# A change to a kernel

A Trainium2 kernel in Tile. Each change is traced through the code before it is run; then its result is given, and at the end why.

## The inputs

From the reference program:

~~~python
D_MODEL = 1024
BATCH = 1
SEQ = 1024
DEPTH = 1
CTX_LEN = 256
GRID_W = 64
W_LRU = 1024
LRU_HEADS = 16
LRU_HEAD_DIM = W_LRU // LRU_HEADS
CONV_W = 4
LRU_C = 8.0
W_FFT = 512
FFT_GROUPS = 4
FFT_GROUP_DIM = W_FFT // FFT_GROUPS
W_POOL = 512
POOL_WINDOWS = (2, 4, 8, 16)
POOL_GROUPS = len(POOL_WINDOWS)
POOL_GROUP_DIM = W_POOL // POOL_GROUPS
N_BRANCH = 3
IN_COLS = 2 * W_LRU + 2 * W_FFT + 2 * W_POOL + N_BRANCH * D_MODEL
SPLIT_POINTS = tuple(int(v) for v in np.cumsum([W_LRU, W_LRU, W_FFT, W_FFT, W_POOL, W_POOL]))
RMS_EPS = 1e-6
POS_BASE = 10000.0
kernel_name = "hybrid_rglru_fourier_pool_dit"
_first_inputs = setup_inputs
_narrow_inputs = setup_inputs
~~~

The reference program's inputs, by name, type and shape:

~~~text
x: float32 [1, 1024, 1024]
c: float32 [1, 1024]
ctx: float32 [1, 256, 1024]
c_ctx: float32 [1024]
norm_g: float32 [1, 1024]
ada_w: float32 [1, 1024, 3072]
ada_b: float32 [1, 3072]
w_in: float32 [1, 1024, 7168]
conv_w: float32 [1, 4, 1024]
conv_b: float32 [1, 1024]
lru_wa: float32 [1, 2, 16, 64, 64]
lru_ba: float32 [1, 2, 1024]
lru_wx: float32 [1, 2, 16, 64, 64]
lru_bx: float32 [1, 2, 1024]
lru_lam: float32 [1, 2, 1024]
fft_w: float32 [1, 4, 128, 128]
pool_w: float32 [1, 4, 128, 128]
pool_scale: float32 [1, 512]
proj_a: float32 [1, 1024, 1024]
proj_b: float32 [1, 512, 1024]
proj_c: float32 [1, 512, 1024]
w_out: float32 [1, 1024, 1024]
final_g: float32 [1024]
~~~

## The kernel

This version passes the check below. Parts that the changes do not touch are left out, as marked.

~~~python
from contextlib import ExitStack
import concourse.bass as bass
import concourse.tile as tile
from concourse import mybir
from concourse._compat import with_exitstack
F32 = mybir.dt.float32
F32R = mybir.dt.float32r
AF = mybir.ActivationFunctionType
ALU = mybir.AluOpType
D = 1024
T = 1024
TC = 256
NK = 8
HALF = 512
EPS = 1e-6
WINS = (2, 4, 8, 16)
O_NG, O_AB, O_CW, O_CB, O_BA, O_BX, O_LAM, O_PS = 0, 8, 32, 64, 72, 88, 104, 120
N_SMALL = 124
B_ULRU, B_ZLRU, B_UF, B_ZF, B_UP, B_ZP, B_G = 0, 8, 16, 20, 24, 28, 32
@with_exitstack
def tile_hybrid_mixer(
# ... lines 22 to 41 left out
    k_row: bass.AP,
    k_col: bass.AP,
    out: bass.AP,
    dbg=None,
):
# ... lines 47 to 69 stand in the diff
        return pacc.tile([128, 1024], F32, tag="acc", name=name)
# ... lines 71 to 79 stand in the diff
    def f(t):
        return t.bitcast(F32)
    def act(o, i, func=AF.Identity, **kw):
        S.activation(out=o, in_=i, func=func, **kw)
    def tt(o, a, b, op):
        V.tensor_tensor(o, a, b, op=op)
    def stt(o, a, s, b, op0, op1, **kw):
        V.scalar_tensor_tensor(o, a, s, b, op0=op0, op1=op1, **kw)
    def dump(name, ap):
        if dbg is not None and name in dbg:
            SP.dma_start(out=dbg[name], in_=ap)
    def split(hi, lo, src, eng="act", low="dve"):
        if eng == "act":
            S.copy(hi, src)
        elif eng == "pool":
            G.tensor_scalar(hi, src, 1.0, 0.0, op0=ALU.mult, op1=ALU.add)
        else:
            V.tensor_copy(hi, src)
        (G if low == "pool" else V).tensor_tensor(lo, src, f(hi), op=ALU.subtract)
    class Weight:
# ... lines 100 to 107 left out
        def low(self, eng):
            eng.tensor_tensor(self.lo, self.raw, f(self.hi), op=ALU.subtract)
            self.raw = None
        def ready(self, eng="act", low="dve"):
            if self.raw is not None:
                self.mk()
                split(self.hi, self.lo, self.raw, eng, low)
                self.raw = None
            return self
    class Queue:
# ... lines 118 to 120 left out
        def load(self, n):
            while len(self.made) < min(n, len(self.items)):
                key, src, shape, two = self.items[len(self.made)]
                self.made.append((key, Weight(key, src, shape, two)))
        def start(self):
            self.load(self.AHEAD)
        def get(self, key):
            for k, w in self.made:
                if k == key:
                    return w
            raise KeyError(key)
        def take(self, key, eng="act", ahead=1, low="dve"):
            assert self.items[self.pos][0] == key, (key, self.items[self.pos][0])
            self.load(self.pos + 1 + max(self.AHEAD, ahead))
            w = self.made[self.pos][1].ready(eng, low)
            for n in range(ahead):
                if self.pos + 1 + n < len(self.made):
                    self.made[self.pos + 1 + n][1].ready(eng, low)
            self.made[self.pos] = (key, None)
            self.pos += 1
            return w
    def mm3(o, pairs, first=True, last=True):
        n = len(pairs)
        for i, (wh, wl, xh, xl) in enumerate(pairs):
            PE.matmul(out=o, lhsT=wl, rhs=xh, start=first and i == 0, stop=False)
            PE.matmul(out=o, lhsT=wh, rhs=xl, start=False, stop=False)
            PE.matmul(out=o, lhsT=wh, rhs=xh, start=False, stop=last and i == n - 1)
    sml = const.tile([128, N_SMALL], F32, name="sml")
# ... lines 149 to 157 left out
    c8 = sc[:, 48:64]
    c4 = sc[:, 64:80]
    tmp = [sc[:, 80 + 16 * i:96 + 16 * i] for i in range(4)]
    rss = sc[:, 144:160]
    ht = {}
    ch = [None] * 2
    cl = [None] * 2
    def hs(k, h):
        return ht[k, h][:, 0:HALF], ht[k, h][:, HALF:T]
    def proj_half(o, w, h, ks=range(NK), **kw):
        mm3(o[:, h * HALF:(h + 1) * HALF],
            [(w.hi[:, k, :], w.lo[:, k, :]) + hs(k, h) for k in ks], **kw)
# ... lines 170 to 172 left out
    def item(key):
# ... lines 174 to 177 left out
        n = int(key[-1])
        if key[:-1] == "bd":
            return key, bdw[n], (128, 4, 128), True
        if key[:-1] == "pa":
            return key, pa[n], KK, False
# ... lines 183 to 190 stand in the diff
    with tc.manual_schedule():
        later = []
        def flush():
            todo = later[:]
            later.clear()
            for t in todo:
                t()
# ... lines 198 to 201 left out
        act(rss[:, 0:1], eps, AF.Exp)
        SP.dma_start(out=sml, in_=small)
        SP.dma_start(out=edge, in_=k_edge)
        SP.dma_start(out=pos, in_=k_pos)
        xt = [f4(f"x{k}") for k in range(NK)]
# ... lines 207 to 215 stand in the diff
        SP.dma_start(out=sb[0], in_=cc[0:1, :].to_broadcast([128, 1024]))
        load_ada(0)
        wt["u0"] = Weight("wu0", in_block(B_ULRU))
        load_ada(1)
        wt["z0"] = Weight("wz0", in_block(B_ZLRU))
        load_ada(2)
# ... lines 222 to 228 stand in the diff
            v = xt[k][:, h0 * HALF:h1 * HALF].rearrange("p (r c) -> p r c", c=64)
            m = (h1 - h0) * n
            if k < 4:
                e = pos[:, k * 16 + h0 * n:k * 16 + h1 * n].unsqueeze(2).to_broadcast([128, m, 64])
# ... lines 233 to 241 stand in the diff
        def warm_up(n):
            for _ in range(n):
                PE.matmul(out=pre_ps[:, 0:512], lhsT=warm[:, 0:128], rhs=warm, start=True, stop=True)
        def rstd_part(vs, pss):
            for v, ps in zip(vs, pss):
                act(v, ps, AF.Ln, scale=1.0 / D, bias=eps)
            for v in vs:
                act(v, v, AF.Exp, scale=-0.5)
        def dot_v(t, v, dst):
# ... lines 251 to 264 left out
        def xr(k, sl, eng):
            eng.tensor_tensor(xt[k][:, sl], xt[k][:, sl], rstd[:, sl], op=ALU.mult)
        def h_hi(k):
            sc_, sh_ = gsc[0][:, k:k + 1], shc[0][:, k:k + 1]
            for h in range(2):
                act(hs(k, h)[0], xt[k][:, H[h]], bias=sh_, scale=sc_)
            for h in range(2):
                act(xt[k][:, H[h]], xt[k][:, H[h]], bias=sh_, scale=sc_)
        def h_lo(k, eng):
# ... lines 274 to 286 stand in the diff
        def ctx_dot(m, eng):
            k, is_sh = m // 2, m % 2
            eng(ada_t.pop(k if is_sh else 8 + k), 1, (shc if is_sh else gsc)[1][:, k:k + 1])
        lam = sml[:, O_LAM:O_LAM + 16]
        t0, t1, t2, t3 = tmp
# ... lines 292 to 310 left out
        ps = [sm("ss0"), sm("ss1")]
# ... lines 312 to 333 left out
        V.tensor_copy(wt["u0"].mk(), wt["u0"].raw)
# ... lines 335 to 344 left out
        fix(1, 0)
        xr(1, FULL, V)
        xr(2, FULL, G)
        wt["z1"].ready("pool", "pool")
# ... lines 349 to 355 stand in the diff
        mod(2)
        h_lo(1, V)
        wave(1, ("u0", "z0"))
# ... lines 359 to 370 stand in the diff
            new_h(k)
            h_hi(k)
            if k < NK - 1:
                mod(k + 1)
# ... lines 375 to 394 left out
        psc = sm("ssc")
        rc = rstd[:, 0:TC]
        sq = junkg[0]
        def ctx_square():
            for i in range(2):
                act(junkg[i], cx[i].rearrange("p k t -> p (k t)"), AF.Square)
            G.tensor_tensor(sq, sq, junkg[1], op=ALU.add)
            for n in (2 * TC, TC):
                G.tensor_tensor(sq[:, 0:n], sq[:, 0:n], sq[:, n:2 * n], op=ALU.add)
        def ctx_sum():
            PE.matmul(out=psc[:, 0:TC], lhsT=ones, rhs=sq[:, 0:TC], start=True, stop=True)
        def ctx_scale(k):
            fix(k, 1)
            v = cx[k // 4][:, k % 4, :]
            stt(v, v, gsc[1][:, k:k + 1], rc, ALU.mult, ALU.mult)
            act(ch[k // 4][:, k % 4, :], v, bias=shc[1][:, k:k + 1])
        def ctx_low(k):
            v = cx[k // 4][:, k % 4, :]
            stt(cl[k // 4][:, k % 4, :], v, shc[1][:, k:k + 1], f(ch[k // 4])[:, k % 4, :], ALU.add, ALU.subtract)
        A = {}
        def preload(func):
            act(rss[:, 0:1], eps, func)
        def U(j, eng="pool", low="dve"):
            w = wt[f"u{j}"] = queue.take(f"u{j}", eng, 2, low)
            pacc_t[f"u{j}"] = acc(f"u{j}")
            for h in range(2):
                proj_half(pacc_t[f"u{j}"], w, h)
        def C(j):
            w = wt.pop(f"u{j}")
            o = pacc_t[f"c{j}"] = sm(f"c{j}")
            mm3(o[:, 0:TC], [(w.hi[:, k, :], w.lo[:, k, :], ch[k // 4][:, k % 4, :], cl[k // 4][:, k % 4, :])
                             for k in range(NK)])
        def Z(j, eng="pool"):
            w = queue.take(f"z{j}", eng)
            pacc_t[f"z{j}"] = acc(f"z{j}")
# ... lines 430 to 566 stand in the diff
            stt(t, t, 1.0, sbg, ALU.mult, ALU.mult, accum_out=gtc[:, d:d + 1])
            tt(gtc[:, d:d + 1], gtc[:, d:d + 1], sml[:, O_AB + 16 + d:O_AB + 17 + d], ALU.add)
        ops = {}
# ... lines 570 to 581 stand in the diff
            tt(a, c, a, ALU.subtract)
            tt(c, c, b, ALU.subtract)
            tt(d, d, c, ALU.subtract)
        def op_split(kk, eng="dve", low="pool"):
            for nm, src in zip(("T3", "T1", "T2", "T4"), quarters.pop(kk)):
# ... lines 587 to 622 stand in the diff
            def prep(self, i):
                x11, x12 = (self.raw[0][:, sl] for sl in H)
                x21, x22 = (self.raw[1][:, sl] for sl in H)
                if i == 0:
# ... lines 627 to 635 left out
                elif i == 4:
                    src = x12
                    G.tensor_tensor(src, src, self.s, op=ALU.subtract)
                elif i == 5:
                    src = x21
# ... lines 641 to 650 stand in the diff
                     for kk in range(4)])
            def evac(self, i):
                ps = self.ps.pop(i)[:, 0:HALF]
                if i < 2:
                    t = self.t[i] = f2(f"c{self.n}_{i}")
# ... lines 656 to 703 stand in the diff
                V.tensor_copy(u[:, 512:513], ue[:, 256:257])
                keep(f"UF{g}", u)
            return [sums, differences, cosines, sines]
        def pool(g, u):
            w = WINS[g]
            hw = w // 2
            st = [u]
# ... lines 711 to 719 stand in the diff
                return go
            def tail():
                cur = st[-1]
                sf = p1.tile([128, 16], F32, tag="t1", name=f"sf{g}")
# ... lines 724 to 731 left out
                if hw > 1:
                    ro = 15 + sum(x // 2 - 1 for x in WINS[:g])
                    tt(q[:, T - hw + 1:T], sf[:, 1:hw], edge[:, ro:ro + hw - 1], ALU.mult)
                    tt(q[:, T - hw + 1:T], q[:, T - hw + 1:T], u[:, T - hw + 1:T], ALU.subtract)
# ... lines 736 to 750 stand in the diff
                pairs.append(Pair(len(pairs), *todo[len(pairs)]))
            return pairs[n]
        def prep_to(n):
            nonlocal done
# ... lines 755 to 784 stand in the diff
        def y_split(j):
            yh[j], yl[j] = r4(f"yh{j}"), r4(f"yl{j}")
            split(yh[j], yl[j], yf[j])
# ... lines 788 to 803 stand in the diff
                if i == 0:
                    queue2.start()
                if i == 3:
                    queue2.get("pa0").ready()
                for j in ((0,), (1, 2), (3,), (4,), (5,))[i - 2] if i > 1 else ():
                    y_split(j)
# ... lines 810 to 823 stand in the diff
                    mm3(o[:, H[h]], [(w.hi[:, k, :], w.lo[:, k, :], yh[k][:, H[h]], yl[k][:, H[h]]) for k in ks],
                        first=0 in ks, last=NK - 1 in ks)
            flush()
            tt(g, g, o, ALU.mult)
        tabs = {}
        TW = (774, 1024, 512)
        def load_tabs():
            off = 0
            for n, wd in enumerate(TW):
                lo = f4(f"tf{n}", (128, wd))
                SP.dma_start(out=lo, in_=k_tab[:, off:off + wd])
                tabs[n] = lo
                off += wd
# ... lines 837 to 843 stand in the diff
                n, sl = 0, slice(b * 258, (b + 1) * 258)
            elif cls < 3:
                n, sl = 1, slice((cls - 1) * 512 + b * 256, (cls - 1) * 512 + (b + 1) * 256)
            else:
                n, sl = 2, slice(b * 256, (b + 1) * 256)
# ... lines 849 to 855 left out
        def group_dft():
            cg, fw = pq["cg"], pq["fw"]
            pq["h"], pq["l"] = [], []
            for n in range(2):
                ps = sm(f"pq{n}")
                PE.matmul(out=ps, lhsT=cg[:, n * 128:(n + 1) * 128], rhs=fw, start=True, stop=True)
                hi, lo = r2(f"pqh{n}"), r2(f"pql{n}")
# ... lines 863 to 866 left out
        def load_fold(g):
            w = fetch(f"UF{g}", f4(f"fo{g}"))
            fh, fl = r4(f"fh{g}"), r4(f"fl{g}")
            ex = p1.tile([128, 2, 128], F32R, tag="t1", name=f"ex{g}")
# ... lines 871 to 875 left out
        def S1(g):
            fh, fl, ex = ff.pop(("f", g))
            o, o2 = acc(f"s1_{g}"), sm(f"s1e_{g}")
            for b in range(8):
                n = b // 4
                ph, pl = pq["h"][n][:, g * 128:(g + 1) * 128], pq["l"][n][:, g * 128:(g + 1) * 128]
                sl = slice(b * 128, (b + 1) * 128)
# ... lines 883 to 885 left out
            ah, al = r4(f"ah{g}"), r4(f"al{g}")
            split(ah, al, o)
            xe = p1.tile([128, 2, 128], F32R, tag="t1", name=f"xe{g}")
            split(xe[:, 0, :], xe[:, 1, :], o2[:, 0:128])
# ... lines 890 to 902 stand in the diff
                    prs.append((ah[:, sl], al[:, sl]) + table(cls, b))
                if cls == 0:
# ... lines 905 to 913 stand in the diff
            cv = c[:, 0:512].rearrange("p (k e) -> p k e", e=2)
            tt(cv, cv, sv, ALU.add)
            z = fetch(f"ZF{g}", f4(f"zf{g}"))
            tt(y[:, 0:512], y[:, 0:512], z[:, 0:512], ALU.mult)
# ... lines 918 to 920 left out
        def load_poolw():
            raw = f4("pwf", (128, 512))
# ... lines 923 to 925 left out
        def load_pool(g):
# ... lines 927 to 929 left out
        def MP(g):
            ph, pl = ff.pop(("p", g))
            o = acc(f"mp{g}")
            sl = slice(g * 128, (g + 1) * 128)
# ... lines 934 to 944 left out
        group_dft()
        split_tabs()
        load_poolw()
        load_fold(0)
# ... lines 949 to 956 stand in the diff
                sl = slice(h * HALF, (h + 1) * HALF)
                mm3(o[:, sl], [(w.hi[:, g0 + g, :], w.lo[:, g0 + g, :], ys[g][0][:, sl],
                                ys[g][1][:, sl]) for g in range(4)])
        gtb = f4("gtb")
# ... lines 961 to 964 left out
        def gate_row(h):
            ps = sm(f"gt{h}")
            PE.matmul(out=ps, lhsT=ones, rhs=diag[h].rearrange("p d c -> p (d c)"), start=True, stop=True)
            S.copy(gtb[:, H[h]], ps)
        ident = p1.tile([128, 128], F32, tag="t1", name="ident")
        SP.dma_start(out=ident, in_=k_mat[:, 128:256])
# ... lines 971 to 997 left out
                gate_row(d - 4)
            if d > 4:
                load_wo(d - 5)
        mh, ml = [None] * 8, [None] * 8
# ... lines 1002 to 1008 stand in the diff
            woh[k], wol[k] = r4(f"woh{k}"), r4(f"wol{k}")
            split(woh[k], wol[k], raw, "act", "pool")
        for d in range(8):
            if d < 6:
# ... lines 1013 to 1022 left out
            g2, m = gates.pop((2, d)), macc[d]
            tt(g2, g2, o, ALU.mult)
            tt(m, m, g2, ALU.add)
        msplit(7)
        dump("m2", f(ml[7]))
        fgt = f4("fgt")
        SP.dma_start(out=fgt, in_=fg.to_broadcast([128, 1024]))
        colt = f2("colt")
# ... lines 1031 to 1037 stand in the diff
                SP.dma_start(out=er[r * 64:(r + 1) * 64, :],
                             in_=k_row[2 * i + r:2 * i + r + 1, :].to_broadcast([64, 512]))
            G.tensor_tensor(xp[i][:, 0:512], xp[i][:, 0:512], er, op=ALU.add)
            G.tensor_tensor(xp[i][:, 512:1024], xp[i][:, 512:1024], colt, op=ALU.add)
        for i in range(3):
            load_res(i)
        po = {}
        def WO(i, ks, first, last):
            if first:
                po[i] = acc(f"o{i}")
            for h in range(2):
                sl = slice(h * HALF, (h + 1) * HALF)
                mm3(po[i][:, sl], [(mh[k][:, i * 128:(i + 1) * 128], ml[k][:, i * 128:(i + 1) * 128],
                                    woh[k][:, sl], wol[k][:, sl]) for k in ks], first=first, last=last)
        def finish(i):
# ... lines 1053 to 1056 left out
            for h in range(2):
                sl = slice(h * HALF, (h + 1) * HALF)
# ... lines 1059 to 1064 left out
            for h in range(2):
                sl = slice(h * HALF, (h + 1) * HALF)
# ... lines 1067 to 1122 left out
    th = lambda k: 2 * np.pi * ((t * k[None, :]) % 1024) / 1024
    ke, ko = 2 * np.arange(256), 2 * np.arange(256) + 1
    ke0 = 2 * np.arange(258)
    ce = np.cos(th(ke0))
# ... lines 1127 to 1129 left out
    co, se, so = np.cos(th(ko)), np.sin(th(ke)), np.sin(th(ko))
# ... lines 1131 to 1144 left out
    bd = np.zeros((8, 128, 4, 128), np.float32)
# ... lines 1146 to 1171 left out
def kernel(**inputs):
# ... lines 1173 to 1176 left out
    for name, a in zip(_NAMES, _layout(inputs)):
        arrays[f"in_{name}"] = a
        args.append(nc.dram_tensor(f"in_{name}", a.shape, mybir.dt.from_np(a.dtype), kind="ExternalInput").ap())
    args.append(nc.dram_tensor("out", (T, D), F32, kind="ExternalOutput").ap())
# ... lines 1181 to 1184 left out
~~~

## The check

Each version is built for the chip and then run in the instruction-level simulator with its race detector on. The run must end, and the outputs must be finite and agree with the reference within bounds. A version can fail by a data race, a semaphore race, a deadlock, NaN or inf, wrong values, a read of memory that it has not written, or a refusal by the build. The simulator fills memory that was never written with NaN and refuses most reads of bytes that still belong to an earlier tile. Tile gives a tile its slot at its first write; tiles of one tag take their slots in the order in which the code first writes them, while other ready work may be reordered; a deadlock over slots is found when the kernel is built.

## Change 1, to the kernel above

~~~diff
--- before.py
+++ after.py
@@ -47,23 +47,18 @@
     nc = tc.nc
     V, S, G, PE, SP = nc.vector, nc.scalar, nc.gpsimd, nc.tensor, nc.sync
     const = ctx.enter_context(tc.tile_pool(name="const", bufs=1))
-    p4 = ctx.enter_context(tc.tile_pool(name="p4", bufs=37))
-    p5 = ctx.enter_context(tc.tile_pool(name="p5", bufs=9))
-    p2 = ctx.enter_context(tc.tile_pool(name="p2", bufs=4))
+    p4 = ctx.enter_context(tc.tile_pool(name="p4", bufs=46))
+    p2 = ctx.enter_context(tc.tile_pool(name="p2", bufs=8))
     p1 = ctx.enter_context(tc.tile_pool(name="p1", bufs=3))
-    pacc = ctx.enter_context(tc.tile_pool(name="pacc", bufs=3, space=bass.MemoryType.PSUM))
+    pacc = ctx.enter_context(tc.tile_pool(name="pacc", bufs=2, space=bass.MemoryType.PSUM))
     pd = ctx.enter_context(tc.tile_pool(name="pd", bufs=1, space=bass.MemoryType.DRAM))
-    psm = ctx.enter_context(tc.tile_pool(name="psm", bufs=2, space=bass.MemoryType.PSUM))
+    psm = ctx.enter_context(tc.tile_pool(name="psm", bufs=4, space=bass.MemoryType.PSUM))
     def f4(name, shape=(128, 1024)):
         return p4.tile(list(shape), F32, tag="t4", name=name)
-    def f5(name, n=1280):
-        return p5.tile([128, n], F32, tag="t5", name=name)
     def f2(name, shape=(128, 512)):
         return p2.tile(list(shape), F32, tag="t2", name=name)
     def r4(name, shape=(128, 1024)):
         return p4.tile(list(shape), F32R, tag="t4", name=name)
-    def r5(name, n=1280):
-        return p5.tile([128, n], F32R, tag="t5", name=name)
     def r2(name, shape=(128, 512)):
         return p2.tile(list(shape), F32R, tag="t2", name=name)
     def acc(name):
@@ -71,9 +66,10 @@
     def sm(name):
         return psm.tile([128, 512], F32, tag="sm", name=name)
     kept = {}
-    def keep(key, t):
-        d = kept[key] = pd.tile([128, 1024], F32, tag="k_" + key, name="k_" + key)
-        SP.dma_start(out=d, in_=t)
+    def keep(key, t, part=slice(0, 1024)):
+        if key not in kept:
+            kept[key] = pd.tile([128, 1024], F32, tag="k_" + key, name="k_" + key)
+        SP.dma_start(out=kept[key][:, part], in_=t)
     def fetch(key, t):
         SP.dma_start(out=t, in_=kept.pop(key))
         return t
@@ -183,8 +179,7 @@
         if key[:-1] == "pb":
             return key, pb[n], KK, False
         return key, pc[n], KK, False
-    seq = ("u1 z2 z3 bd0 z4 g0 bd1 u2 z5 bd2 u3 z6 bd3 u4 z7 bd4 u5 g1 bd5 u6 g2 bd6 u7 g3 bd7 g4 "
-           "g5").split()
+    seq = "u1 z2 z3 u2 u3 u4 u5 u6 u7".split()
     queue = Queue([item(k) for k in seq])
     seq = ("pa0 pa1 pa2 pa3 pa4 pa5 pa6 pa7 pb0 pb1 pb2 pb3 pc0 pc1 pc2 pc3").split()
     queue2 = Queue([item(k) for k in seq])
@@ -207,9 +202,9 @@
         ada_t = {}
         def load_ada(k):
             for n in (8 + k, k):
-                ada_t[n] = f5(f"ada{n}", 1024) if n in (12, 13, 14, 15) else f4(f"ada{n}")
+                ada_t[n] = f4(f"ada{n}")
                 SP.dma_start(out=ada_t[n], in_=ada[n])
-        sb = [f5("sb0", 1024), f5("sb1", 1024)]
+        sb = [f4("sb0"), f4("sb1")]
         wt = {}
         for k in range(NK):
             SP.dma_start(out=xt[k], in_=xT[k])
@@ -222,7 +217,6 @@
         wt["z1"] = Weight("wz1", in_block(B_ZLRU + 1))
         load_ada(3)
         SP.dma_start(out=sb[1], in_=cc[1:2, :].to_broadcast([128, 1024]))
-        load_ada(4)
         cx = []
         def add_pos(k, h0=0, h1=2):
             n = HALF // 64
@@ -233,9 +227,9 @@
             else:
                 e = pos[:, 64 + (k - 4) * 64:64 + (k - 3) * 64].unsqueeze(1).to_broadcast([128, m, 64])
             V.tensor_tensor(v, v, e, op=ALU.add)
-        rstd = f5("rstd", 1024)
+        rstd = f4("rstd")
         junk = p2.tile([128, 1024], mybir.dt.bfloat16, tag="t2", name="junk")
-        junkg = [f5("junkg0", 1024), f5("junkg1", 1024)]
+        junkg = [f4("junkg0"), f4("junkg1")]
         pre_ps = acc("warm")
         H = [slice(0, HALF), slice(HALF, T)]
         FULL = slice(0, T)
@@ -274,13 +268,16 @@
             for h in range(2):
                 hi, lo = hs(k, h)
                 eng.tensor_tensor(lo, xt[k][:, H[h]], f(hi), op=ALU.subtract)
+            keep(f"x{k}", xt[k])
         def wave(k, names):
             for n in range(3):
                 for nm in names:
                     w, o = wt[nm], pacc_t[nm]
                     for h in range(2):
-                        PE.matmul(out=o[:, H[h]], lhsT=(w.lo if n == 1 else w.hi)[:, k, :], rhs=hs(k, h)[n // 2],
+                        PE.matmul(out=bank(o, h), lhsT=(w.lo if n == 1 else w.hi)[:, k, :], rhs=hs(k, h)[n // 2],
                                   start=k == 0 and n == 0, stop=k == NK - 1 and n == 2)
+        def bank(o, h):
+            return o[h] if isinstance(o, list) else o[:, H[h]]
         def new_h(k):
             for h in range(2):
                 ht[k, h] = r4(f"h{k}_{h}")
@@ -349,7 +346,7 @@
         for k in range(3, NK):
             xr(k, FULL, G)
         h_lo(0, V)
-        pacc_t = {"u0": acc("u0"), "z0": acc("z0"), "z1": acc("z1")}
+        pacc_t = {"u0": acc("u0"), "z0": acc("z0"), "z1": [sm("z1a"), sm("z1b")]}
         wave(0, ("u0", "z0"))
         new_h(1)
         h_hi(1)
@@ -359,12 +356,11 @@
         wave(0, ("z1",))
         wave(1, ("z1",))
         act(sb[1], sb[1], AF.Silu)
-        load_ada(5)
         dots = list(range(16))
         for k in range(2, NK):
-            if k + 4 < NK:
-                load_ada(k + 4)
-            if k == 4:
+            if k + 2 < NK:
+                load_ada(k + 2)
+            if k == 6:
                 for i in range(2):
                     cx.append(f4(f"cx{i}", (128, 4, TC)))
                     SP.dma_start(out=cx[i], in_=cT[i])
@@ -430,137 +426,152 @@
             for h in range(2):
                 proj_half(pacc_t[f"z{j}"], w, h)
         def ZA(j):
-            A["sz", j] = f4(f"sz{j}")
-            act(A["sz", j], pacc_t.pop(f"z{j}"), AF.Silu)
-        def conv_center(j, o, ps, n):
-            act(o, ps[:, 0:n], bias=sml[:, O_CB + j:O_CB + j + 1], scale=sml[:, O_CW + 16 + j:O_CW + 17 + j])
-        def conv_taps(j, o, ps, n):
-            cw = lambda i: sml[:, O_CW + i * 8 + j:O_CW + i * 8 + j + 1]
-            stt(o[:, 2:n], ps[:, 0:n - 2], cw(0), o[:, 2:n], ALU.mult, ALU.add)
-            stt(o[:, 1:n], ps[:, 0:n - 1], cw(1), o[:, 1:n], ALU.mult, ALU.add)
-            stt(o[:, 0:n - 1], ps[:, 1:n], cw(3), o[:, 0:n - 1], ALU.mult, ALU.add)
-        def CVL0(j):
-            A["xc", j] = f5(f"xc{j}")
-            conv_center(j, A["xc", j][:, TC:], pacc_t[f"u{j}"], T)
-        def CVL1(j):
-            conv_taps(j, A["xc", j][:, TC:], pacc_t.pop(f"u{j}"), T)
-        def CVL(j):
-            CVL0(j)
-            CVL1(j)
+            z = f4(f"sz{j}")
+            o = pacc_t.pop(f"z{j}")
+            if isinstance(o, list):
+                for h in range(2):
+                    act(z[:, H[h]], o[h], AF.Silu)
+            else:
+                act(z, o, AF.Silu)
+            keep(f"z{j}", z)
+        def conv_center(j, o, u, n):
+            act(o, u[:, 0:n], bias=sml[:, O_CB + j:O_CB + j + 1], scale=sml[:, O_CW + 16 + j:O_CW + 17 + j])
+        def conv_tap(j, o, u, n, i):
+            cw = sml[:, O_CW + i * 8 + j:O_CW + i * 8 + j + 1]
+            if i < 2:
+                stt(o[:, 2 - i:n], u[:, 0:n - 2 + i], cw, o[:, 2 - i:n], ALU.mult, ALU.add)
+            else:
+                stt(o[:, 0:n - 1], u[:, 1:n], cw, o[:, 0:n - 1], ALU.mult, ALU.add)
+        def conv(j, u):
+            xc = A["xc", j] = f4(f"xc{j}")
+            def last():
+                conv_tap(j, xc, u, T, 3)
+                if j % 2:
+                    keep(f"xc{j}", A.pop(("xc", j)))
+            return [lambda: conv_center(j, xc, u, T), lambda: conv_tap(j, xc, u, T, 0),
+                    lambda: conv_tap(j, xc, u, T, 1), last]
+        xcc = [f4(f"xcc{i}") for i in range(2)]
+        kxcc = pd.tile([128, 2048], F32, tag="k_xcc", name="k_xcc")
         def CVC(j):
-            xc = A["xc", j]
-            ps = pacc_t.pop(f"c{j}")
-            conv_center(j, xc[:, 0:TC], ps, TC)
-            conv_taps(j, xc[:, 0:TC], ps, TC)
-            xh, xl = A["xh", j], A["xl", j] = r5(f"xh{j}"), r5(f"xl{j}")
-            split(xh, xl, xc, "dve")
-        def CV(j):
-            CVL(j)
-            CVC(j)
-        def BD(j):
-            w = queue.take(f"bd{j}", "pool")
-            xh, xl = A.pop(("xh", j)), A.pop(("xl", j))
-            small_ps = None
-            for m, (dr, kind) in enumerate(((0, "r"), (0, "i"), (1, "r"), (1, "i"))):
-                o = acc(f"bd{j}_{m}")
-                if m % 2 == 0:
-                    small_ps = sm(f"bdc{j}_{m}")
-                oc = small_ps[:, (m % 2) * TC:(m % 2 + 1) * TC]
-                for lo, hi, dst in ((TC, TC + HALF, o[:, 0:HALF]), (TC + HALF, TC + T, o[:, HALF:T]), (0, TC, oc)):
-                    mm3(dst, [(w.hi[:, m, :], w.lo[:, m, :], xh[:, lo:hi], xl[:, lo:hi])])
-                g = A[kind, j, dr] = f5(f"{kind}{j}_{dr}")
-                bcol = (O_BA if kind == "r" else O_BX) + dr * 8 + j
-                bias = sml[:, bcol:bcol + 1]
-                lat = g[:, TC:] if dr == 0 else g[:, 0:T]
-                cxt = g[:, 0:TC] if dr == 0 else g[:, T:]
-                act(lat, o, AF.Sigmoid, bias=bias)
-                act(cxt, oc, AF.Sigmoid, bias=bias)
-        def IX(j):
-            xc = A.pop(("xc", j))
-            i0, i1 = A["i", j, 0], A["i", j, 1]
-            G.tensor_tensor(i0, i0, xc, op=ALU.mult)
-            G.tensor_tensor(i1[:, 0:T], i1[:, 0:T], xc[:, TC:], op=ALU.mult)
-            G.tensor_tensor(i1[:, T:], i1[:, T:], xc[:, 0:TC], op=ALU.mult)
-        def EXP(j):
-            for dr in range(2):
-                a = A["a", j, dr] = f5(f"a{j}_{dr}")
-                r = A["r", j, dr]
-                act(a, r, AF.Exp, scale=c8[:, dr * 8 + j:dr * 8 + j + 1])
-                act(r, r, AF.Tanh, scale=c4[:, dr * 8 + j:dr * 8 + j + 1])
-        def SQ(j):
-            for dr in range(2):
-                r = A["r", j, dr]
+            o = xcc[j // 4][:, (j % 4) * TC:(j % 4 + 1) * TC]
+            u = pacc_t.pop(f"c{j}")
+            conv_center(j, o, u, TC)
+            for i in (0, 1, 3):
+                conv_tap(j, o, u, TC, i)
+            if j % 4 == 3:
+                SP.dma_start(out=kxcc[:, (j // 4) * T:(j // 4 + 1) * T], in_=xcc[j // 4])
+        GATES = ((0, "r"), (1, "r"), (0, "i"), (1, "i"))
+        def lru(j):
+            t = {}
+            def weight(dr, kind):
+                n = 2 * dr + (kind == "i")
+                return t["wh"][:, n, :], t["wl"][:, n, :]
+            def bias(dr, kind):
+                b = (O_BA if kind == "r" else O_BX) + dr * 8 + j
+                return sml[:, b:b + 1]
+            def col(v, dr):
+                return v[:, dr * 8 + j:dr * 8 + j + 1]
+            def load():
+                xc = t["xc"] = A.pop(("xc", j)) if j % 2 == 0 else fetch(f"xc{j}", f4(f"xc{j}"))
+                t["xcc"] = p1.tile([128, TC], F32, tag="t1", name=f"xcc{j}")
+                SP.dma_start(out=t["xcc"], in_=kxcc[:, j * TC:(j + 1) * TC])
+                t["wf"] = f2(f"bd{j}_f", (128, 4, 128))
+                SP.dma_start(out=t["wf"], in_=bdw[j])
+                t["xh"], t["xl"] = r4(f"xh{j}"), r4(f"xl{j}")
+                split(t["xh"], t["xl"], xc, "act", "pool")
+            def split_small():
+                x = t["xs"] = r2(f"xs{j}")
+                split(x[:, 0:TC], x[:, TC:], t["xcc"], "dve")
+                t["wh"], t["wl"] = r2(f"bd{j}_h", (128, 4, 128)), r2(f"bd{j}_l", (128, 4, 128))
+                split(t["wh"], t["wl"], t.pop("wf"), "act")
+            def gates_c():
+                o = t["oc"] = acc(f"bdc{j}")
+                x = t.pop("xs")
+                for n, (dr, kind) in enumerate(GATES):
+                    mm3(o[:, n * TC:(n + 1) * TC], [weight(dr, kind) + (x[:, 0:TC], x[:, TC:])])
+            def gate(dr, kind):
+                o = t["o", kind] = acc(f"bd{kind}{j}_{dr}")
+                for h in range(2):
+                    mm3(o[:, H[h]], [weight(dr, kind) + (t["xh"][:, H[h]], t["xl"][:, H[h]])])
+            def sigmoid(dr, kind):
+                g = t[kind] = f4(f"{kind}{j}_{dr}")
+                act(g, t.pop(("o", kind)), AF.Sigmoid, bias=bias(dr, kind))
+            def sigmoid_c():
+                g, o = t["gc"], t.pop("oc")
+                for n, (dr, kind) in enumerate(GATES):
+                    act(g[:, n * TC:(n + 1) * TC], o[:, n * TC:(n + 1) * TC], AF.Sigmoid, bias=bias(dr, kind))
+            def p2():
+                gates_c()
+                preload(AF.Sigmoid)
+            def p3():
+                t["gc"] = f4(f"gc{j}")
+                sigmoid_c()
+                gate(0, "r")
+            def p4():
+                sigmoid(0, "r")
+                gate(0, "i")
+            def p5():
+                sigmoid(0, "i")
+                i = t["gc"][:, 2 * TC:].rearrange("p (d t) -> p d t", d=2)
+                tt(i, i, t.pop("xcc").unsqueeze(1).to_broadcast([128, 2, TC]), ALU.mult)
+            def exp(dr):
+                a = t["a"] = f4(f"a{j}_{dr}")
+                r = t["r"]
+                act(a, r, AF.Exp, scale=col(c8, dr))
+                act(r, r, AF.Tanh, scale=col(c4, dr))
+                G.tensor_tensor(t["i"], t["i"], t["xc"], op=ALU.mult)
+            def p6():
+                a, r = f2(f"ac{j}"), t["gc"]
+                t["ac"] = a
+                for dr in range(2):
+                    sl = slice(dr * TC, (dr + 1) * TC)
+                    act(a[:, sl], r[:, sl], AF.Exp, scale=col(c8, dr))
+                    act(r[:, sl], r[:, sl], AF.Tanh, scale=col(c4, dr))
+                exp(0)
+            def p7():
+                r = t["gc"][:, 0:2 * TC]
                 act(r, r, AF.Sqrt)
-        def BB(j, dr):
-            a, r, i = A["a", j, dr], A["r", j, dr], A["i", j, dr]
-            stt(r, a, 1.0, r, ALU.add, ALU.mult)
-            tt(r, r, i, ALU.mult)
-        def SCAN(j, dr):
-            a, b, o = A.pop(("a", j, dr)), A.pop(("r", j, dr)), A["i", j, dr]
-            if dr:
-                a, b, o = a[:, ::-1], b[:, ::-1], o[:, ::-1]
-            V.tensor_tensor_scan(o, a, b, 0.0, op0=ALU.mult, op1=ALU.add)
-        def Y(j):
-            h = A.pop(("i", j, 0))[:, TC:]
-            y = A["y", j] = A.pop(("sz", j))
-            tt(h, h, A.pop(("i", j, 1))[:, 0:T], ALU.add)
-            tt(y, y, h, ALU.mult)
-            keep(f"y{j}", A.pop(("y", j)))
-        def gate_evac(b, d):
-            def e(o):
-                g = f4(f"g{b}_{d}")
-                act(g, o, AF.Sigmoid)
-                keep(f"g{b}_{d}", g)
-            return e
-        def P(key, evac, eng="act", low="dve"):
-            w = queue.take(key, eng, 1, low)
-            o = acc(key)
-            for h in range(2):
-                proj_half(o, w, h)
-            flush()
-            evac(o)
-        ctx_square()
-        ZA(0)
-        U(1, "pool", "pool")
-        ctx_sum()
-        ZA(1)
-        rstd_part([rc], [psc[:, 0:TC]])
-        CVL0(0)
-        ch[:] = [r4(f"ch{i}", (128, 4, TC)) for i in range(2)]
-        cl[:] = [r4(f"cl{i}", (128, 4, TC)) for i in range(2)]
-        while dots:
-            ctx_dot(dots.pop(0), dot_v)
-        for k in range(NK):
-            ctx_scale(k)
-            if k:
-                ctx_low(k - 1)
-        ctx_low(NK - 1)
-        Z(2)
-        CVL1(0)
-        C(0)
-        C(1)
-        ZA(2)
-        CVC(0)
-        CVL(1)
-        CVC(1)
-        Z(3)
-        preload(AF.Sigmoid)
-        BD(0)
-        EXP(0)
-        IX(0)
-        SQ(0)
-        ZA(3)
-        Z(4)
-        BB(0, 0)
-        SCAN(0, 0)
-        BB(0, 1)
-        SCAN(0, 1)
-        P("g0", gate_evac(0, 0), "pool", "pool")
-        Y(0)
-        BD(1)
+                act(t["r"], t["r"], AF.Sqrt)
+            def p8():
+                a, r, i = t["ac"], t["gc"][:, 0:2 * TC], t["gc"][:, 2 * TC:]
+                stt(r, a, 1.0, r, ALU.add, ALU.mult)
+                tt(r, r, i, ALU.mult)
+                V.tensor_tensor_scan(i[:, 0:TC], a[:, 0:TC], r[:, 0:TC], 0.0, op0=ALU.mult, op1=ALU.add)
+                V.tensor_tensor_scan(i[:, TC:][:, ::-1], a[:, TC:][:, ::-1], r[:, TC:][:, ::-1], 0.0,
+                                     op0=ALU.mult, op1=ALU.add)
+                t["s"] = i[:, TC - 1:TC], i[:, TC:TC + 1]
+            def bb(dr):
+                a, r, i = t["a"], t["r"], t["i"]
+                stt(r, a, 1.0, r, ALU.add, ALU.mult)
+                tt(r, r, i, ALU.mult)
+            def scan(dr):
+                a, b, o = t.pop("a"), t.pop("r"), t.pop("i")
+                t["h", dr] = o
+                if dr:
+                    a, b, o = a[:, ::-1], b[:, ::-1], o[:, ::-1]
+                V.tensor_tensor_scan(o, a, b, t["s"][dr], op0=ALU.mult, op1=ALU.add)
+            def p10():
+                scan(0)
+                gate(1, "r")
+                preload(AF.Sigmoid)
+            def p11():
+                sigmoid(1, "r")
+                gate(1, "i")
+            def p13():
+                exp(1)
+                t.pop("xc")
+                t["z"] = fetch(f"z{j}", f4(f"z{j}"))
+            def p17():
+                G.tensor_tensor(t["h", 0], t["h", 0], t["h", 1], op=ALU.add)
+            def p18():
+                y = t.pop("z")
+                tt(y, y, t["h", 0], ALU.mult)
+                keep(f"y{j}", y)
+            return [load, split_small, p2, p3, p4, p5, p6, p7, p8, lambda: bb(0), p10, p11, lambda: sigmoid(1, "i"), p13,
+                    lambda: act(t["r"], t["r"], AF.Sqrt), lambda: bb(1), lambda: scan(1), p17, p18]
         adg = {}
         def gate_load(d):
-            adg[d] = f5(f"adg{d}", 1024)
+            adg[d] = f4(f"adg{d}")
             SP.dma_start(out=adg[d], in_=ada[16 + d])
         def gate_dot(d):
             t = adg.pop(d)
@@ -570,12 +581,9 @@
         for kk in range(4):
             ops["Y11", kk], ops["Y21", kk], ops["Y22", kk] = hs(kk, 0), hs(kk + 4, 0), hs(kk + 4, 1)
         quarters = {}
-        def op_whole(kk):
-            t = [f4(f"qa{kk}"), f4(f"qb{kk}")]
-            q = quarters[kk] = [t[n // 2][:, H[n % 2]] for n in range(4)]
-            for o, (k, h) in zip(q, ((kk, 1), (kk, 0), (kk + 4, 1), (kk + 4, 0))):
-                hi, lo = hs(k, h)
-                G.tensor_tensor(o, f(hi), f(lo), op=ALU.add)
+        def op_load(kk):
+            a, c = (fetch(f"x{k}", f4(f"x{k}w")) for k in (kk, kk + 4))
+            quarters[kk] = a[:, H[1]], a[:, H[0]], c[:, H[1]], c[:, H[0]]
         def op_sums(kk):
             a, b, c, d = quarters[kk]
             tt(b, a, b, ALU.subtract)
@@ -587,36 +595,53 @@
                 t = r4(f"{nm}_{kk}")
                 ops[nm, kk] = t[:, 0:HALF], t[:, HALF:T]
                 split(t[:, 0:HALF], t[:, HALF:T], src, eng, low)
-        for j in range(2, 8):
-            EXP(j - 1)
-            IX(j - 1)
-            SQ(j - 1)
-            U(j)
-            if j > 5:
-                op_sums(j - 6)
-                op_split(j - 6)
-            BB(j - 1, 0)
-            SCAN(j - 1, 0)
+        def run_all(pieces):
+            for p in pieces:
+                p()
+        ctx_square()
+        ZA(0)
+        U(1, "pool", "pool")
+        ctx_sum()
+        ZA(1)
+        rstd_part([rc], [psc[:, 0:TC]])
+        cv0 = conv(0, pacc_t["u0"])
+        cv0[0]()
+        ch[:] = [r4(f"ch{i}", (128, 4, TC)) for i in range(2)]
+        cl[:] = [r4(f"cl{i}", (128, 4, TC)) for i in range(2)]
+        while dots:
+            ctx_dot(dots.pop(0), dot_v)
+        for k in range(NK):
+            ctx_scale(k)
+            if k:
+                ctx_low(k - 1)
+        ctx_low(NK - 1)
+        run_all(cv0[1:])
+        Z(2)
+        C(0)
+        C(1)
+        ZA(2)
+        run_all(conv(1, pacc_t["u1"]))
+        op_load(0)
+        op_sums(0)
+        op_split(0, "act")
+        CVC(0)
+        CVC(1)
+        Z(3)
+        for j in range(2, NK):
+            if j < 5:
+                op_load(j - 1)
+                op_sums(j - 1)
+                op_split(j - 1, "act")
+            wt[f"u{j}"] = queue.take(f"u{j}", "act", 1)
             C(j)
-            CV(j)
-            if j < 6:
-                ZA(j + 2)
-            preload(AF.Sigmoid)
-            BB(j - 1, 1)
-            SCAN(j - 1, 1)
-            if j < 5:
-                Z(j + 3)
-            else:
-                P(f"g{j - 4}", gate_evac(0, j - 4), "pool")
-            Y(j - 1)
-            if j > 4:
-                op_whole(j - 5)
-            BD(j)
+            if j == 2:
+                ZA(3)
+            CVC(j)
         PROD = ("Y11", "T1", "Y21", "T2", "Y22", "T3", "T4")
         class Pair:
             def __init__(self, n, keys, func):
                 self.n, self.keys, self.func = n, keys, func
-                self.raw = [f4(k + "_f") if n else f5(k + "_f", 1024) for k in keys]
+                self.raw = [f4(k + "_f") for k in keys]
                 for t, k in zip(self.raw, keys):
                     SP.dma_start(out=t, in_=item(k)[1].rearrange("p k o -> p (k o)"))
                 self.w, self.ps, self.t = [None] * 7, {}, {}
@@ -641,10 +666,10 @@
                     G.tensor_tensor(src, x11, src, op=ALU.subtract)
                 else:
                     src = x22
-                w = self.w[i] = r5(f"w{self.n}_{i}", 1024)
+                w = self.w[i] = r4(f"w{self.n}_{i}")
                 split(w[:, 0:HALF], w[:, HALF:T], src)
             def product(self, i):
-                ps = self.ps[i] = (sm if i in (1, 4) else acc)(f"p{self.n}_{i}")
+                ps = self.ps[i] = sm(f"p{self.n}_{i}")
                 w, self.w[i] = self.w[i], None
                 mm3(ps[:, 0:HALF],
                     [(w[:, kk * 128:(kk + 1) * 128], w[:, HALF + kk * 128:HALF + (kk + 1) * 128]) + ops[PROD[i], kk]
@@ -656,48 +681,59 @@
                     S.copy(t, ps)
                     return
                 a, d = self.t[0], self.t[1]
+                whole = self.keys[0][0] in "uU"
                 if i == 2:
-                    self.out = [f4(self.keys[0]), f4(self.keys[1])]
-                    tt(self.out[0][:, H[0]], a, ps, ALU.add)
+                    if whole:
+                        self.out = [f4(k) for k in self.keys]
+                        self.part = lambda b, h: self.out[b][:, H[h]]
+                    else:
+                        self.part = lambda b, h: f2(f"{self.keys[b]}_{h}")
+                    o = self.part(0, 0)
+                    tt(o, a, ps, ALU.add)
+                    self.finish(0, 0, o)
                 elif i == 3:
                     tt(a, a, ps, ALU.add)
                     self.t[2] = f2(f"c{self.n}_2")
                     G.tensor_tensor(self.t[2], a, d, op=ALU.add)
                 elif i == 4:
-                    tt(self.out[0][:, H[1]], self.t[2], ps, ALU.add)
-                    self.finish(0)
+                    o = self.part(0, 1)
+                    tt(o, self.t[2], ps, ALU.add)
+                    self.finish(0, 1, o)
                 elif i == 5:
                     tt(a, a, ps, ALU.add)
-                    G.tensor_tensor(self.out[1][:, H[1]], a, d, op=ALU.add)
+                    o = self.part(1, 1)
+                    G.tensor_tensor(o, a, d, op=ALU.add)
+                    self.finish(1, 1, o)
                 else:
-                    tt(self.out[1][:, H[0]], a, ps, ALU.add)
-                    self.finish(1)
-            def finish(self, b):
-                o, key = self.out[b], self.keys[b]
-                if key[:2] == "UF":
-                    extra.extend(fold(int(key[2]), o))
-                elif key[:2] == "UP":
-                    extra.extend(pool(int(key[2]), o))
-                else:
-                    if self.func is not None:
-                        act(o, o, self.func)
-                    keep(key, o)
+                    o = self.part(1, 0)
+                    tt(o, a, ps, ALU.add)
+                    self.finish(1, 0, o)
+            def finish(self, b, h, o):
+                key = self.keys[b]
+                if key[0] in "uU":
+                    if b != h:
+                        return extra.extend({"u": conv, "UF": lambda g, u: fold(g, u),
+                                             "UP": lambda g, u: pool(g, u)}[key[:-1]](int(key[-1]), self.out[b]))
+                    return
+                if self.func is not None:
+                    act(o, o, self.func)
+                keep(key, o, H[h])
         extra = []
         def fold(g, u):
             t = []
             def sums():
-                t.append(f5(f"fold{g}"))
+                t.append(f4(f"fold{g}"))
                 ue = t[0][:, 0:513]
                 tt(ue[:, 1:512], u[:, 1:512], u[:, 1023:512:-1], ALU.add)
                 V.tensor_copy(ue[:, 0:513:512], u[:, 0:513:512])
             def differences():
-                tt(t[0][:, 641:1152], u[:, 1:512], u[:, 1023:512:-1], ALU.subtract)
+                tt(t[0][:, 513:1024], u[:, 1:512], u[:, 1023:512:-1], ALU.subtract)
             def cosines():
                 ue = t[0][:, 0:513]
                 tt(u[:, 0:256], ue[:, 0:256], ue[:, 512:256:-1], ALU.add)
                 tt(u[:, 256:512], ue[:, 0:256], ue[:, 512:256:-1], ALU.subtract)
             def sines():
-                ue, uo = t[0][:, 0:513], t[0][:, 640:1152]
+                ue, uo = t[0][:, 0:513], t[0][:, 512:1024]
                 tt(u[:, 513:768], uo[:, 1:256], uo[:, 511:256:-1], ALU.subtract)
                 tt(u[:, 769:1024], uo[:, 1:256], uo[:, 511:256:-1], ALU.add)
                 V.tensor_copy(u[:, 768:769], uo[:, 256:257])
@@ -711,9 +747,7 @@
             def double(n):
                 def go():
                     cur = st[-1]
-                    nx = f5(f"pd{g}_{n}") if len(st) % 2 else f4(f"pd{g}_{n}")
-                    if len(st) > 2:
-                        nx = st[-2]
+                    nx = st[-2] if len(st) > 2 else f4(f"pd{g}_{n}")
                     tt(nx[:, n:T], cur[:, n:T], cur[:, 0:T - n], ALU.add)
                     V.tensor_copy(nx[:, 0:n], cur[:, 0:n])
                     st.append(nx)
@@ -736,15 +770,13 @@
                 keep(f"UP{g}", q[:, 0:T])
             return [double(2 ** n) for n in range(g + 1)] + [tail]
         todo = []
-        for n in ("F0", "F2", "P0", "P2"):
-            a, b = n, n[0] + str(int(n[1]) + 1)
-            todo.append((("U" + a, "U" + b), None))
-            todo.append((("Z" + a, "Z" + b), AF.Silu))
-        for a, b in zip("g6 h0 h2 h4 h6 i0 i2 i4 i6".split(), "g7 h1 h3 h5 h7 i1 i3 i5 i7".split()):
-            todo.append(((a, b), AF.Sigmoid))
+        for k in ("g0 g2 z4 u2 g4 g6 z6 h0 u4 h2 h4 h6 ZF0 u6 ZF2 ZP0 ZP2 i0 i2 UF0 UF2 UP0 UP2 i4 i6").split():
+            func = {"g": AF.Sigmoid, "h": AF.Sigmoid, "i": AF.Sigmoid, "z": AF.Silu, "Z": AF.Silu}.get(k[0])
+            todo.append(((k, k[:-1] + str(int(k[-1]) + 1)), func))
         pairs = []
         steps = [(n, i) for n in range(len(todo)) for i in range(7)]
-        LOOK = 4
+        LOOK = 3
+        LRU0, LRUN = 2, 18
         done = 0
         def pair(n):
             while len(pairs) < min(len(todo), n + 1):
@@ -755,30 +787,15 @@
             while done < min(len(steps), n):
                 m, q = steps[done]
                 pair(m).prep(q)
-                if q == (3 if m > 6 else 5):
-                    pair(m + 1) if m + 1 < len(todo) else None
+                if q == 4 and m + 1 < len(todo):
+                    pair(m + 1)
                 done += 1
+        at = {}
+        for j in range(NK):
+            for n, p in enumerate(lru(j)):
+                at.setdefault(LRU0 + LRUN * j + n, []).append(p)
         pair(0)
-        op_sums(2)
-        op_split(2, "dve", "dve")
-        EXP(7)
-        IX(7)
-        SQ(7)
-        op_whole(3)
-        queue.get("g5").ready("dve")
-        P("g4", gate_evac(0, 4))
-        op_sums(3)
-        prep_to(1)
-        op_split(3, "dve", "pool")
-        BB(7, 0)
-        SCAN(7, 0)
         prep_to(LOOK)
-        BB(7, 1)
-        SCAN(7, 1)
-        P("g5", gate_evac(0, 5))
-        prep_to(4)
-        for k in range(4):
-            ht.pop((k, 1))
         yf, yh, yl = [None] * 8, [None] * 8, [None] * 8
         def y_load(j):
             yf[j] = fetch(f"y{j}", f4(f"yf{j}"))
@@ -788,16 +805,6 @@
         for st, (n, i) in enumerate(steps):
             prep_to(st + 1 + LOOK)
             pairs[n].product(i)
-            if st == 3:
-                Y(7)
-            if (n, i) == (7, 0):
-                sbg = f5("sbg", 1024)
-                SP.dma_start(out=sbg, in_=cc[0:1, :].to_broadcast([128, 1024]))
-                act(sbg, sbg, AF.Silu)
-            if i == 0 and 7 < n < 16:
-                gate_load(n - 8)
-            if i == 4 and 7 < n < 16:
-                gate_dot(n - 8)
             if n == len(todo) - 1:
                 for j in ((0, 1), (2, 3), (4, 5), (6, 7))[i] if i < 4 else ():
                     y_load(j)
@@ -810,14 +817,17 @@
             if st:
                 m, q = steps[st - 1]
                 pairs[m].evac(q)
+            for p in at.pop(st, ()):
+                p()
             if extra:
                 extra.pop(0)()
+        assert not extra and not at
         pairs[steps[-1][0]].evac(steps[-1][1])
         pairs.clear()
         macc = [None] * 8
         def PA(d):
             w = queue2.take(f"pa{d}")
-            g = macc[d] = fetch(f"g0_{d}" if d < 6 else f"g{d}", f4(f"m{d}"))
+            g = macc[d] = fetch(f"g{d}", f4(f"m{d}"))
             o = acc(f"pa{d}")
             for ks in [(k,) for k in range(NK)] if d == 0 else [range(NK)]:
                 for h in range(2):
@@ -837,7 +847,7 @@
         def split_tabs():
             for n, wd in enumerate(TW):
                 raw = tabs[n]
-                tabs[n] = (r5(f"th{n}", wd), r5(f"tl{n}", wd))
+                tabs[n] = (r4(f"th{n}", (128, wd)), r4(f"tl{n}", (128, wd)))
                 split(*tabs[n], raw)
         def table(cls, b):
             if cls == 0:
@@ -890,13 +900,13 @@
             ff["a", g] = (ah, al, xe)
         ysb, ysc = [None] * 4, [None] * 4
         def bsplit(y, name):
-            h, l = r5(name + "h", 1024), r4(name + "l")
+            h, l = r4(name + "h"), r4(name + "l")
             split(h, l, y)
             return h, l
         def S2(g):
             ah, al, xe = ff.pop(("a", g))
-            o, o2 = acc(f"s2_{g}"), sm(f"s2e_{g}")
-            for cls, dst in ((0, o2[:, 0:258]), (1, o[:, 512:768]), (2, o[:, 0:256]), (3, o[:, 256:512])):
+            ce, co, sv = sm(f"ce{g}"), sm(f"co{g}"), sm(f"sv{g}")
+            for cls, dst in ((0, ce[:, 0:258]), (1, co[:, 0:256]), (2, sv[:, 0:256]), (3, sv[:, 256:512])):
                 prs = []
                 for b in range(2):
                     sl = slice(cls * 256 + b * 128, cls * 256 + (b + 1) * 128)
@@ -905,9 +915,9 @@
                     prs.append((xe[:, 0, :], xe[:, 1, :]) + table(0, 2))
                 mm3(dst, prs)
             c = f4(f"cs{g}")
-            S.copy(c[:, 0:513:2], o2[:, 0:257])
-            S.copy(c[:, 1:512:2], o[:, 512:768])
-            sv = o[:, 0:512].rearrange("p (e k) -> p k e", e=2)
+            S.copy(c[:, 0:513:2], ce[:, 0:257])
+            S.copy(c[:, 1:512:2], co[:, 0:256])
+            sv = sv.rearrange("p (e k) -> p k e", e=2)
             y = f4(f"yb{g}")
             tt(y[:, 0:512].rearrange("p (k e) -> p k e", e=2), c[:, 0:512].rearrange("p (k e) -> p k e", e=2), sv,
                ALU.subtract)
@@ -949,8 +959,16 @@
         def run(keys):
             for key in keys.split():
                 kind, g = key[:-1], int(key[-1])
-                {"A": PA, "p": load_pool, "s1": S1, "s2": S2, "f": load_fold, "mp": MP}[kind](g)
-        run("A1 s10 f1 A2 s20 s11 f2 A3 s21 s12 f3 A4 s22 s13 A5 s23 A6 A7")
+                {"A": PA, "p": load_pool, "s1": S1, "s2": S2, "f": load_fold, "mp": MP, "G": gate_step}[kind](g)
+        sbg = f4("sbg")
+        SP.dma_start(out=sbg, in_=cc[0:1, :].to_broadcast([128, 1024]))
+        act(sbg, sbg, AF.Silu)
+        def gate_step(d):
+            gate_load(d)
+            if d:
+                gate_dot(d - 1)
+        run("A1 s10 f1 G0 A2 s20 s11 f2 G1 A3 s21 s12 f3 G2 A4 s22 s13 G3 A5 s23 G4 A6 G5 A7 G6 G7")
+        gate_dot(7)
         flush()
         def PB(w, ys, o, g0=0):
             for h in range(2):
@@ -1002,7 +1020,7 @@
         def msplit(d):
             m = macc[d]
             macc[d] = None
-            mh[d], ml[d] = r5(f"mh{d}", 1024) if d < 4 else r4(f"mh{d}"), r4(f"ml{d}")
+            mh[d], ml[d] = r4(f"mh{d}"), r4(f"ml{d}")
             split(mh[d], ml[d], m)
         def split_wo(k):
             raw = wol[k]
@@ -1031,7 +1049,7 @@
         SP.dma_start(out=colt, in_=k_col)
         xp = {}
         def load_res(i):
-            xp[i] = f5(f"xr{i}", 1024)
+            xp[i] = f4(f"xr{i}")
             er = f2(f"er{i}")
             SP.dma_start(out=xp[i], in_=xn[i * 128:(i + 1) * 128, :])
             for r in range(2):
~~~

### Trace

1. Hunks in order.
   - Pools: p4 becomes 46 slots, p5 is gone, p2 becomes 8, pacc 2, psm 4; `f5`/`r5` are removed.
   - `keep` can write part of a DRAM tile.
   - The queue list is shortened to u1, z2, z3, u2..u7.
   - `load_ada`, `sb`, `rstd` and `junkg` move to t4; adaLN loads come two trips ahead.
   - `h_lo` stores `x{k}`; `wave` uses `bank`; z1 sits in two `sm` tiles.
   - LRU is rewritten as 19 pieces per j, with context kept in `kxcc`.
   - `op_load` replaces `op_whole`. The early loop makes u weights and context convolutions, besides the `op_load`, `op_sums` and `op_split` calls and `ZA(3)`.
   - `Pair` evacuates halves, `todo` has 25 pairs, LOOK is 3, and `at` schedules LRU pieces.
   - Macc names, tables, `S2` banks, `gate_step`, `msplit` and `load_res` change.

2. Space. Before: 37·4096 + 9·5120 + 4·2048 = 205824 bytes. After: 46·4096 + 8·2048 = 204800. The new t1 tile `xcc{j}` is 256 floats, 1024 bytes, the size of `ex{g}`. PSUM is 2·2 + 4·1 = 8 banks, as 3·2 + 2 was. It fits.

3. Early PSUM slots. Does `U(1)` find an acc slot? u0 and z0 hold both; `ZA(0)` reads z0 first, so the slot frees. `Z(2)` follows `run_all(cv0[1:])`, the last reads of u0; `Z(3)` follows `ZA(2)` and `conv(1, ...)`. For sm, z1a, z1b and psc make 3. No cycle.

4. `wave` on z1: `bank(o, h)` gives a whole one-bank tile per half with `start` only at k=0, n=0. Each half owns its bank, so no first matmul clears another group's bits.

5. Are adaLN tables loaded in time? Trip k=2 loads 4 and then calls `mod(3)`; k=3 loads 5 and calls `mod(4)`. Each printed use has its load one trip earlier. The `mod` body is left out.

6. `op_load(kk)` fetches `x{kk}` and `x{kk+4}`. The in-place `act(xt[k][:, H[h]], ...)` makes xt the unrounded h, and `keep` follows in `h_lo`. Order `a[H1], a[H0], c[H1], c[H0]` equals the old (kk,1),(kk,0),(kk+4,1),(kk+4,0). Values match hi+lo.

7. Does `lru` give the same recurrence? Old forward order is context then latent. Now the context scan ends at `i[:, TC-1:TC]`, which seeds the forward scan. The reversed context scan ends at its column 0, `i[:, TC:TC+1]`, which seeds the reversed latent scan. Gate index n = 2·dr + (i) matches the old enumeration r0, i0, r1, i1. `gc` holds r0 r1 i0 i1, and `ac` holds a0 a1. Local names p2, p4 shadow pools only inside `lru`; `load` uses p1, which is not redefined there. Gpsimd operands there are all SBUF.

8. `gates_c` puts two 256-column groups in one bank. Each finishes before the next starts; the Trainium skill's PSUM page says `first_mm` clears bits, not data, so finished sums stay.

9. Producers for fetches. lru j starts at st 2+18j.
   - xc1 and `kxcc` are written before the loop.
   - Pair u2 is n=3, steps 21..27; its conv pieces run at 26..29 and 30..33. lru(2) loads at 38, lru(3) at 56.
   - u4 is n=8, steps 56..62; xc4 is ready by 64, needed at 74.
   - u6 is n=13, steps 91..97, needed at 110.
   - z4/z5 come from n=2, z6/z7 from n=6, read at 87 and later.
   - y7 is kept at 2+126+18=146; `y_load` starts at 168.

10. Asserts. The last `at` key is 146 of 175 steps. Late extra pieces: UF 16 from st 138 to 153, UP0/UP1 5 to 158, UP2/UP3 9 from 159 on. All end before 174, so `not extra and not at` holds.

11. t2 slots, 8. Pair side: c0, c1, c2, one part tile and the next pair's `s` (creation left out; taken as one) peak at 5 in evac 4. LRU side during an evac: wh, wl plus xs or ac, 3. Sum 8. After an evac of 3 there are c0, c1, c2 = 3, and `split_small` needs wf, xs, wh, wl = 4. Sum 7. It just fits.

12. t4 slots, 46, in the main loop. Does the removed `ht.pop((k, 1))` hold four slots? `ops` is never cleared, yet the passing kernel later fills 16 yh/yl tiles beside 28 operands; 44 plus the rest would not fit its 37. Releases therefore follow the last access. Operands: 12 ht + 16 T = 28.
    - At st 29 (i=1): four w tiles and four raws (`q == 4` makes the next pair) = 8.
    - lru(1), n=9: xc, xh, xl, gc, r, i, a = 7.
    - out0, out1 and xc2 = 3. Total 46.
    - st 64 gives n=8, the same 46; st 99 gives n=7, the same. st 100 has already released out0.

13. Other t4 stretches. At j=4 before the loop: 12 ht, 12 T, two loads and four new T, ch/cl 4, xc0, xcc1, and roughly four weight tiles come to about 40. Around A4 in the table phase: yh/yl 16, macc 5, four ysb, six tables, fh/fl, ah/al, pool weights 2, sbg, one adg and about five weight tiles come to about 44. AHEAD and a few loads are left out, so these are estimates.

14. `fold`: `ue` is columns 0..512, and differences go to 513..1023, 511 columns. `uo` starts at 512, but only uo[1:], uo[511:256:-1] and uo[256] are read, so column 512 is not misused.

15. `S2`: ce 258, co 256, sv 2·256 columns in three sm banks of four. cls 2 ends before cls 3 starts in sv. Reads are ce[0:257], co[0:256] and all of sv, each written. `tt` has one PSUM input.

16. `Pair.finish`: b=0 completes at i=4 (h=1), b=1 at i=6 (h=0); `b != h` fires exactly then. Partial keeps cover H[0] and H[1] of each DRAM tile. Names g0..g7 match the `fetch(f"g{d}")` in `PA`.

17. Weighing. No wrong index, missing producer or illegal operand appeared. The riskiest new access is the t4 first write at st 29, closed by the exact count 46 in step 12. The estimates of step 13 leave some deadlock risk. The forecast is a pass.

Verdict before the run: it passes the check (chance of passing: 77 in 100).

### Result

The version passed the check.

## Why change 1 passed

A near version deadlocked:

~~~text
DeadlockException: Deadlock detected!
Tile al3_6434 (needed by I-6436, InstTensorTensor from kernel.py::94) is waiting for a slot of tag 't4' of pool 'p4' (bufs=46); all of that tag's slots are held by adg0_5883, adg1_5885, adg2_5887, adg3_5889, adg4_5891, adg5_5893, adg6_5895, adg7_5897, ah3_6433, b0h_6102, b0l_6103, b1h_6251, b1l_6252, b2h_6400, b2l_6401, m0_5781, m1_5905, m2_6010, m3_6159, m4_6308, pa6_f_6302, pwh_5865, pwl_5866, sbg_5880, th0_5851, th1_5855, th2_5859, tl0_5852, tl1_5856, tl2_5860, yh0_5652, yh1_5682, yh2_5686, yh3_5708, yh4_5728, yh5_5749, yh6_5763, yh7_5767, yl0_5653, yl1_5683, yl2_5687, yl3_5709, yl4_5729, y [cut]
[cut]
~~~

From that version to this one:

~~~diff
--- before.py
+++ after.py
@@ -960,13 +960,14 @@
             for key in keys.split():
                 kind, g = key[:-1], int(key[-1])
-                {"A": PA, "p": load_pool, "s1": S1, "s2": S2, "f": load_fold, "mp": MP}[kind](g)
+                {"A": PA, "p": load_pool, "s1": S1, "s2": S2, "f": load_fold, "mp": MP, "G": gate_step}[kind](g)
         sbg = f4("sbg")
         SP.dma_start(out=sbg, in_=cc[0:1, :].to_broadcast([128, 1024]))
         act(sbg, sbg, AF.Silu)
-        for d in range(NK):
+        def gate_step(d):
             gate_load(d)
-        run("A1 s10 f1 A2 s20 s11 f2 A3 s21 s12 f3 A4 s22 s13 A5 s23 A6 A7")
-        for d in range(NK):
-            gate_dot(d)
+            if d:
+                gate_dot(d - 1)
+        run("A1 s10 f1 G0 A2 s20 s11 f2 G1 A3 s21 s12 f3 G2 A4 s22 s13 G3 A5 s23 G4 A6 G5 A7 G6 G7")
+        gate_dot(7)
         flush()
         def PB(w, ys, o, g0=0):
~~~

The near version broke in the table phase, where most of the large tiles share the 46 slots of tag `t4`. The near version ran `gate_load(d)` for all eight d before `run(...)` and `gate_dot(d)` only after it. Its message shows the cost: `al3` waits while `adg0` to `adg7` hold eight slots. The rest are 16 yh/yl (the list is cut after yl4, and 46 fits if yl5 to yl7 follow), six b tiles, six tables, m0 to m4, `pwh`, `pwl`, `ah3`, `pa6_f` and `sbg`, which is 46 in all.

The waiting instruction is the low half of `split(ah, al, o)` in `S1(3)`, on Vector. The adg tiles are last read by `gate_dot`, written later. Under `tc.manual_schedule()` those Vector reads likely stay behind the blocked subtract, so no slot comes free.

This version's `gate_step` loads d and then calls `gate_dot(d - 1)`, so in written order at most two adg tiles are live. By `s13`, G0 to G2 have run and only `adg2` is undotted. The same list then has 46 - 8 + 1 = 39 holders, and `al3` is the 40th. `gate_dot(7)` closes the last one.

That a tile takes its slot at its first write comes from the check text. That it keeps the slot until its last access is read from the message, which lists the adg tiles as holders while their reads by `gate_dot` are still to come.

The trace in hindsight. The forecast was right. No step that the verdict needs is false; step 13 takes about five weight tiles in t4 around A4, and the message, at `s13` after A4, lists one, `pa6_f`, the pa4 and pa5 tiles being released by then. Step 12, an exact t4 count of 46 at st 29, and step 13, which counted one adg tile, carried the verdict. Step 13 is an estimate: it sums to 44 around A4, with AHEAD and several loads unseen, and it does not follow the count to `al3`, where six b tiles are held and not four. It never names `gate_step` or `gate_dot(d - 1)` as what keeps the count low. Step 11 guesses the creation of `s`, and step 5 rests on the left-out body of `mod`. The pass settles, for the build and the simulator, the doubts over t4 and t2 slots; the chip was not run.

To carry over. When pools are merged into one tag, count the live tiles at the peak of every phase, late ones included, and check that a batch of preloaded tiles is consumed before the peak and not after it.
